# A change to a kernel

A Trainium2 kernel in Tile. Each change is traced through the code before it is run; then its result is given, and at the end why.

## The inputs

From the reference program:

~~~python
D_MODEL = 1024
BATCH = 1
SEQ = 1024
DEPTH = 1
HEAD_DIM = 64
DSA_HEADS = 8
DSA_WIDTH = DSA_HEADS * HEAD_DIM
IDX_HEADS = 8
IDX_DIM = 32
TOPK_MAX = 256
DIFF_HEADS = 4
DIFF_DIM = 64
DIFF_VDIM = 2 * DIFF_DIM
DIFF_QK_WIDTH = DIFF_HEADS * 2 * DIFF_DIM
DIFF_WIDTH = DIFF_HEADS * DIFF_VDIM
DIFF_SUBLN_EPS = 1e-5
N_BRANCH = 2
ROPE_THETA = 500000.0
ROT_FRACTION = 4
ROT_DIM_HEAD = HEAD_DIM // ROT_FRACTION
ROT_DIM_IDX = IDX_DIM // ROT_FRACTION
Q_BLOCK = 128
FFN_MULT = 256
D_FF = -(-8 * D_MODEL // (3 * FFN_MULT)) * FFN_MULT
NORM_EPS = 1e-6
IN_SPLITS = (
    DSA_WIDTH,
    DSA_WIDTH,
    DSA_WIDTH,
    IDX_HEADS * IDX_DIM,
    IDX_DIM,
    IDX_HEADS,
    DIFF_QK_WIDTH,
    DIFF_QK_WIDTH,
    DIFF_WIDTH,
    N_BRANCH * D_MODEL,
)
D_IN = sum(IN_SPLITS)
kernel_name = 'hybrid_dsa_diffattn_gated_block'
_drawn_inputs = setup_inputs
def setup_inputs(seed: int = 0) -> dict:
    key = jax.random.key(seed)
    ks = jax.random.split(key, 20)
    f32 = jnp.float32
    def normal(k, shape, std):
        return jax.random.normal(k, shape, dtype=f32) * std
    def gain(k, shape):
        return 1.0 + normal(k, shape, 0.02)
    return {
        'x': normal(ks[0], (BATCH, SEQ, D_MODEL), 1.0),
        'positions': jnp.broadcast_to(jnp.arange(SEQ, dtype=jnp.int32), (BATCH, SEQ)),
        'norm_mix_g': gain(ks[1], (DEPTH, D_MODEL)),
        'w_in': normal(ks[2], (DEPTH, D_MODEL, D_IN), D_MODEL ** -0.5),
        'idx_k_norm_g': gain(ks[3], (DEPTH, IDX_DIM)),
        'idx_k_norm_b': normal(ks[4], (DEPTH, IDX_DIM), 0.02),
        'diff_lambda_q1': normal(ks[5], (DEPTH, DIFF_DIM), 0.1),
        'diff_lambda_k1': normal(ks[6], (DEPTH, DIFF_DIM), 0.1),
        'diff_lambda_q2': normal(ks[7], (DEPTH, DIFF_DIM), 0.1),
        'diff_lambda_k2': normal(ks[8], (DEPTH, DIFF_DIM), 0.1),
        'diff_subln_g': gain(ks[9], (DEPTH, DIFF_VDIM)),
        'gate_b': normal(ks[10], (DEPTH, N_BRANCH * D_MODEL), 0.02),
        'w_branch_dsa': normal(ks[11], (DEPTH, DSA_WIDTH, D_MODEL), DSA_WIDTH ** -0.5),
        'w_branch_diff': normal(ks[12], (DEPTH, DIFF_WIDTH, D_MODEL), DIFF_WIDTH ** -0.5),
        'w_out': normal(ks[13], (DEPTH, D_MODEL, D_MODEL), D_MODEL ** -0.5),
        'norm_ffn_g': gain(ks[14], (DEPTH, D_MODEL)),
        'w_ffn_in': normal(ks[15], (DEPTH, D_MODEL, 2 * D_FF), D_MODEL ** -0.5),
        'w_ffn_out': normal(ks[16], (DEPTH, D_FF, D_MODEL), D_FF ** -0.5),
        'norm_final_g': gain(ks[17], (D_MODEL,)),
    }
def setup_inputs(seed=0):
    import zlib
    import numpy as np
    out = dict(_drawn_inputs(seed))
    spreads = {}
    factors = {'norm_mix_g': 2.824,
     'idx_k_norm_g': 8.0,
     'idx_k_norm_b': 8.0,
     'diff_lambda_q1': 8.0,
     'diff_lambda_k2': 3.304,
     'diff_subln_g': 5.651,
     'gate_b': 8.0,
     'norm_ffn_g': 4.165,
     'norm_final_g': 2.872}
    for name, (base, spread) in spreads.items():
        noise = np.random.default_rng([zlib.crc32(name.encode()), seed]).standard_normal(out[name].shape)
        drawn = base * np.exp(spread * noise) if base else spread * noise
        out[name] = __import__('jax').numpy.asarray(drawn.astype(out[name].dtype))
    for name, factor in factors.items():
        out[name] = (out[name] * factor).astype(out[name].dtype)
    return out
~~~

## The kernel

This version passes the check below. Parts that the changes do not touch are left out, as marked.

~~~python
import math
from contextlib import ExitStack
import concourse.bass as bass
import concourse.tile as tile
from concourse import mybir
from concourse._compat import with_exitstack
F32 = mybir.dt.float32
F32R = mybir.dt.float32r
BF = mybir.dt.bfloat16
I32 = mybir.dt.int32
AF = mybir.ActivationFunctionType
OP = mybir.AluOpType
AX = mybir.AxisListType
PSUM = bass.MemoryType.PSUM
DRAM = bass.MemoryType.DRAM
P = 128
S = 1024
D = 1024
NT = S // P
KC = D // P
F = 2816
NF = F // P
N_TOP = 256
LAM_INIT = 0.8 - 0.6 * math.exp(-0.3 * 0)
EPS = 1e-6
SUB_EPS = 1e-5
# ... lines 27 to 29 left out
FREQ = [1.0, 0.1939227432012558, 0.03760603070259094, 0.007292664609849453,
        0.0014142135623842478, 0.00027424818836152554, 5.3182957344688475e-05,
        1.0313385246263351e-05]
def _pi_parts():
    v, parts = 2.0 * math.pi, []
    for _ in range(4):
        e = math.floor(math.log2(v)) - 7
        p = math.floor(v / 2.0 ** e) * 2.0 ** e
        parts.append(p)
# ... lines 39 to 52 stand in the diff
        return ps.tile([P, 4, P], F32, name="tr")
    def big_bank():
        return ps.tile([P, 2, 512], F32, name="big")
    ident = const.tile([P, P], F32, name="ident")
    identb = const.tile([P, P], BF, name="identb")
    caus = const.tile([P, P], F32, name="caus")
    causb = const.tile([P, P], BF, name="causb")
# ... lines 60 to 62 left out
    G.affine_select(ident, ident, pattern=[[-1, P]], compare_op=OP.is_equal, fill=0.0, base=0,
                    channel_multiplier=1)
    G.affine_select(caus, zero, pattern=[[-1, P]], compare_op=OP.is_ge, fill=NEG, base=0,
                    channel_multiplier=1)
    V.tensor_copy(identb, ident)
    V.tensor_copy(causb, caus)
    def column(src, n, name):
        t = const.tile([P, n], F32, name=name)
        nc.sync.dma_start(t, src)
        return t
    def row(src, n, name, pool=const):
        t = pool.tile([P, n], F32, name=name)
        nc.sync.dma_start(t, bass.AP(tensor=src.tensor, offset=src.offset, ap=[[0, P], [1, n]]))
        return t
    nhalf = const.tile([P, NT], F32, name="nhalf")
    G.memset(nhalf, -0.5)
    def rsqrt(dst, ssq, n, eps):
        k = ssq.shape[-1]
        v = small.tile([P, NT], F32, name="rs_v")
        V.tensor_scalar(v[:, :k], ssq, 1.0 / n, eps, op0=OP.mult, op1=OP.add)
        G.tensor_tensor(dst, v[:, :k], nhalf[:, :k], op=OP.pow)
# ... lines 84 to 142 stand in the diff
    PASS = ((0, 0), (1, 0), (0, 1))
    class Weights:
        def __init__(self, pool, raw, n, tag=""):
            self.pool, self.raw, self.n, self.tag = pool, raw, n, tag
        def get(self, src, lo_eng=G, tag="", n=None):
            w = src.shape[-1]
            raw = self.pool.tile([P, 1024], F32, name="raw", bufs=self.raw)
            nc.sync.dma_start(raw[:, :w], src)
            hi = self.pool.tile([P, 1024], F32R, name="whi" + tag, bufs=n or self.n)
            lo = self.pool.tile([P, 1024], F32R, name="wlo" + tag, bufs=n or self.n)
            split(hi[:, :w], lo[:, :w], raw[:, :w], lo_eng)
            return hi, lo
    def norm(pool, xt, grow, **kw):
        h = pool.tile([P, D], F32, **(kw or {"name": "h"}))
        sq = small.tile([P, 1], F32, name="ssq")
        A.activation(h, xt, AF.Square, accum_out=sq)
        r = small.tile([P, 1], F32, name="rstd")
        rsqrt(r, sq, D, EPS)
        V.scalar_tensor_tensor(h, xt, r, grow, op0=OP.mult, op1=OP.mult)
        return h
    def to_T(h, hi, lo):
        for q in range(2):
            pt = tr_bank()
# ... lines 166 to 169 left out
    def halves(i):
        ext = (i + 1) * P
        return (1, ext) if ext <= 512 else (2, ext // 2)
    ph = ExitStack()
    bs = ExitStack()
    bp = bs.enter_context(tc.tile_pool(name="bias", bufs=1, side="right"))
    bias = [bp.tile([P, (i + 1) * P], BF, name=f"bias{i}") for i in range(NT)]
    for i in range(2):
        if i:
            G.memset(bias[i][:, :i * P], 0.0)
        V.tensor_copy(bias[i][:, i * P:], caus)
    hp = ph.enter_context(tc.tile_pool(name="hT", bufs=1))
    hT = [hp.tile([P, KC, S], F32R, name="hT_hi"), hp.tile([P, KC, S], F32R, name="hT_lo")]
# ... lines 183 to 203 stand in the diff
        for k in range(KC):
            for a, b in PASS:
                T.matmul(pt[:, :296], lhsT=hT[a][:, k, t * P:(t + 1) * P],
# ... lines 207 to 245 stand in the diff
                A.activation(q4, ix[:, g * P:(g + 1) * P].rearrange("p (h d) -> p h d", h=4)
                             [:, :, None, :].to_broadcast([P, 4, 4, 32]), AF.Copy)
                tr = tr_bank()
                for j in range(4):
                    T.transpose(tr[:, j, :], q4[:, j].rearrange("p a b -> p (a b)"), ident)
                A.activation(qst[:, 4 * g:4 * g + 4, :], tr, AF.Copy)
                V.tensor_sub(qst[64:128, 4 * g:4 * g + 4, :], tr[64:128],
                             qst[64:128, 4 * g:4 * g + 4, :].bitcast(F32))
            nh, w = halves(t)
# ... lines 255 to 286 left out
    def pump(us, lg):
        debt["us"] += us
        for _ in range(lg):
            c = next(lg_it, None)
            if c is None:
                break
            debt["us"] -= c
        while debt["us"] > 0:
            c = next(tk_it, None)
            if c is None:
                debt["us"] = 0.0
                break
            debt["us"] -= c
    with tc.tile_pool(name="xin", bufs=2) as xp:
        xts = {}
        def load_x(i):
            xts[i] = xp.tile([P, D], F32, name="xt")
            nc.sync.dma_start(xts[i], x[i * P:(i + 1) * P, :])
        load_x(0)
        grow = row(g_mix, D, "grow", xp)
# ... lines 307 to 314 stand in the diff
                hs[i + 1] = norm(xp, xts[i + 1], grow)
# ... lines 316 to 354 stand in the diff
                n = 0
# ... lines 356 to 393 stand in the diff
        pump(10.2, 0)
    pump(1000.0, 0)
    ph.close()
    at = ExitStack()
    W2 = Weights(at.enter_context(tc.tile_pool(name="w2", bufs=1)), 2, 4)
    op_ = at.enter_context(tc.tile_pool(name="oT", bufs=1))
    oT = [op_.tile([P, 4, S], F32R, name="oT_hi"), op_.tile([P, 4, S], F32R, name="oT_lo")]
# ... lines 401 to 429 stand in the diff
        n = max(w, 256)
        sp_ = big_bank()
        for u in range(nh):
            for j, kk_ in enumerate((kh_, kl_)):
                last = j == 1 and not (causal and u == nh - 1)
                T.matmul(sp_[:, u, :n], lhsT=q[:, t * P:(t + 1) * P], rhs=kk_[:, u * w:u * w + n],
                         start=j == 0, stop=last)
# ... lines 437 to 450 stand in the diff
        return at_
    def pv(at_, t, v):
        o = mm_bank()
        for c in range(t + 1):
            T.matmul(o[:, :P], lhsT=at_[:, c, :], rhs=v[:, c, :], start=c == 0, stop=c == t)
        return o
    def finish_T(o_rows, chunk, scale):
        for half in range(2):
            tr = tr_bank()
            for j in range(4):
                T.transpose(tr[:, j, :], o_rows[:, half * 4 + j, :], ident)
            tf = tr.rearrange("p a b -> p (a b)")
            hi, lo = (o[:, chunk, half * 512:half * 512 + 512] for o in oT)
# ... lines 464 to 477 left out
        return bt.rearrange("p a b -> p (a b)")
    class Unit:
        pass
    rows_of = {}
    def rows_tile(key):
# ... lines 483 to 523 stand in the diff
            if u.h == 2:
                u.wb.extend(W2.get(w_bdiff[k]) for k in range(4))
    def dsa_A(u):
        sv, nh = scores(maps[1, u.m], u.t, False)
        ms = ap_.tile([P, S], F32, name="ms", bufs=2)
        msv = ms[:, :u.ext].rearrange("p (u w) -> p u w", u=nh)
        mx = small.tile([P, 1], F32, name="mx")
# ... lines 531 to 548 stand in the diff
            bt = branch(u.wb, c)
            gt = ap_.tile([P, S], F32, name="gt")
            nc.sync.dma_start(gt, gate_dr[8 + c])
            V.tensor_mul(gt, bt, gt)
            nc.sync.dma_start(mb_dr[c], gt)
        if u.last and u.m % 2 == 1:
            finish_T(rows_of.pop((1, u.h)), u.h, None)
        if u.last and u.m == 1:
            wa.extend(W2.get(w_bdsa[k]) for k in range(4))
    units, wbd, wa = [], [], []
    for h in range(4):
        st = Unit()
        for j, t in enumerate(ORDER):
# ... lines 562 to 568 stand in the diff
            u = Unit()
# ... lines 570 to 595 stand in the diff
        def fetch_o(n):
            if n < 8 and n not in wot:
                wot[n] = W3.get(w_out[n // 2, n % 2])
        def load_gate(c):
            gt = mw.tile([P, S], F32, name="gt")
            mb = mw.tile([P, S], F32, name="mb")
# ... lines 602 to 605 left out
        for c in range(KC):
            if c + 1 < KC:
                gts[c + 1] = load_gate(c + 1)
            gt, mb = gts.pop(c)
# ... lines 610 to 612 left out
            for half, act in enumerate((actA, actB)):
                split(act[0][:, c, :], act[1][:, c, :], gt[:, half * 512:half * 512 + 512], V)
            if c >= 4:
                fetch_o(c - 4)
    at.close()
    fx = ctx.enter_context(tc.tile_pool(name="fx", bufs=1))
    x2 = [fx.tile([P, D], F32, name=f"x2_{i}") for i in range(NT)]
# ... lines 620 to 625 stand in the diff
        def h2_T(i):
            act = actC if i < 4 else actA
            sl = slice(i % 4 * P, i % 4 * P + P)
            to_T(hq.pop(i), act[0][:, :, sl], act[1][:, :, sl])
        for q in range(4):
            for i in range(NT):
                act = actA if i < 4 else actB
                pt = mm_bank()
# ... lines 634 to 639 left out
                        n += 1
                sl = slice(q * 256, q * 256 + 256)
                V.tensor_add(x2[i][:, sl], pt[:, :256], x2[i][:, sl])
                if q == 3:
# ... lines 644 to 677 stand in the diff
                for j, w in enumerate((wg_, wu)):
                    n = 0
                    for k in range(KC):
                        for a, b in PASS:
                            T.matmul(gu[:, j, :], lhsT=w[b][:, k * P:(k + 1) * P],
                                     rhs=h2[u][a][:, k, :], start=n == 0, stop=n == 23)
                            n += 1
                    if j == 0:
                        si = fa.tile([P, 512], F32, name="si")
# ... lines 687 to 704 stand in the diff
        return np.asarray(i[n])
    def cols(v):
        return np.ascontiguousarray(np.asarray(v).reshape(-1, P).T)
    def moving(w, n, m):
        c = w.shape[1] // n
        return np.ascontiguousarray(
            w.reshape(-1, m, P, c, n).transpose(3, 0, 2, 1, 4).reshape(c, -1, P, m * n))
    def station(w):
        c = w.shape[1] // P
        return np.ascontiguousarray(
            w.reshape(-1, P, c, P).transpose(2, 1, 0, 3).reshape(c, P, -1))
    w = f("w_in")[0]
    a = {}
# ... lines 718 to 724 stand in the diff
    a["ikb"] = np.ascontiguousarray(f("idx_k_norm_b")[0])
    a["lams"] = np.concatenate([f(f"diff_lambda_{n}")[0] for n in ("q1", "k1", "q2", "k2")])
    a["sub_g"] = cols(f("diff_subln_g")[0])
    a["gate_b"] = cols(f("gate_b")[0])
    a["w_bdsa"] = np.ascontiguousarray(f("w_branch_dsa")[0].reshape(4, P, D))
    a["w_bdiff"] = np.ascontiguousarray(f("w_branch_diff")[0].reshape(4, P, D))
    a["w_out"] = moving(f("w_out")[0], 256, 4)
    a["g_ffn"] = np.ascontiguousarray(f("norm_ffn_g")[0])
    a["w_ffi"] = station(f("w_ffn_in")[0])
# ... lines 734 to 740 stand in the diff
    from concourse.bass_utils import run_bass_kernel_spmd as _run
    nc = _bacc.Bacc("TRN2", target_bir_lowering=False, num_devices=1)
    lay = _layout(inputs)
    arrays, args = {}, []
    for name in _ORDER:
        v = lay[name]
        arrays[f"in_{name}_dram"] = v
        args.append(nc.dram_tensor(f"in_{name}_dram", v.shape, mybir.dt.from_np(v.dtype),
                                   kind="ExternalInput").ap())
    args.append(nc.dram_tensor("out_0_dram", (S, D), F32, kind="ExternalOutput").ap())
# ... lines 751 to 754 left out
~~~

## The check

Each version is built for the chip and then run in the instruction-level simulator with its race detector on. The run must end, and the outputs must be finite and agree with the reference within bounds. A version can fail by a data race, a semaphore race, a deadlock, NaN or inf, wrong values, a read of memory that it has not written, or a refusal by the build. The simulator fills memory that was never written with NaN and refuses most reads of bytes that still belong to an earlier tile. Tile gives a tile its slot at its first write; tiles of one tag take their slots in the order in which the code first writes them, while other ready work may be reordered; a deadlock over slots is found when the kernel is built.

## Change 1, to the kernel above

~~~diff
--- before.py
+++ after.py
@@ -39,14 +39,14 @@
         v -= p
     return parts
 @with_exitstack
-def block_kernel(ctx, tc, x, pos, g_mix, w_qkv, w_idx, w_gate, ikg, ikb, lams, sub_g, gate_b,
+def block_kernel(ctx, tc, x, pos, g_mix, w_qk, w_v, q_scale, w_idx, w_gate, ikg, ikb, lams, sub_g, gate_b,
                  w_bdsa, w_bdiff, w_out, g_ffn, w_ffi, w_ffo, g_fin, out):
     nc = tc.nc
     V, A, G, T = nc.vector, nc.scalar, nc.gpsimd, nc.tensor
     const = ctx.enter_context(tc.tile_pool(name="const", bufs=1))
     dram = ctx.enter_context(tc.tile_pool(name="scratch", bufs=1, space=DRAM))
     ps = ctx.enter_context(tc.tile_pool(name="ps", bufs=2, space=PSUM))
-    small = ctx.enter_context(tc.tile_pool(name="small", bufs=12))
+    small = ctx.enter_context(tc.tile_pool(name="small", bufs=10))
     def mm_bank():
         return ps.tile([P, 512], F32, name="mm")
     def tr_bank():
@@ -84,59 +84,8 @@
     def split(hi, lo, src, lo_eng):
         A.activation(hi, src, AF.Copy)
         lo_eng.tensor_sub(lo, src, hi.bitcast(F32))
-    posi = const.tile([P, NT], I32, name="posi")
-    nc.sync.dma_start(posi, pos)
-    gb = column(gate_b, 16, "gb")
-    sg = column(sub_g, 1, "sg")
-    V.tensor_scalar(sg, sg, 1.0 - LAM_INIT, None, op0=OP.mult)
-    kg = row(ikg, 32, "kg")
-    kb = row(ikb, 32, "kb")
-    lam_t = row(lams, 256, "lam_t")
-    posf = const.tile([P, NT], F32, name="posf")
-    V.tensor_copy(posf, posi)
-    csH = const.tile([P, NT, 2, 8], F32, name="csH")
-    snH = const.tile([P, NT, 2, 8], F32, name="snH")
-    csI = const.tile([P, NT, 2, 4], F32, name="csI")
-    snI = const.tile([P, NT, 2, 4], F32, name="snI")
-    MAGIC = 1.5 * 2.0 ** 23
-    with tc.tile_pool(name="rope", bufs=1) as rp:
-        ang = rp.tile([P, NT, 8], F32, name="ang")
-        kk = rp.tile([P, NT, 8], F32, name="kk")
-        kh = rp.tile([P, NT, 8], F32, name="kh")
-        sn = rp.tile([P, NT, 8], F32, name="sn")
-        cs = rp.tile([P, NT, 8], F32, name="cs")
-        for f in range(8):
-            V.tensor_scalar(ang[:, :, f], posf, FREQ[f], None, op0=OP.mult)
-        V.tensor_scalar(kk, ang, 1.0 / (2.0 * math.pi), None, op0=OP.mult)
-        V.tensor_scalar(kk, kk, MAGIC, None, op0=OP.add)
-        V.tensor_scalar(kk, kk, -MAGIC, None, op0=OP.add)
-        V.tensor_scalar(kh, kk, 4096.0 * MAGIC, None, op0=OP.add)
-        V.tensor_scalar(kh, kh, -4096.0 * MAGIC, None, op0=OP.add)
-        V.tensor_sub(kk, kk, kh)
-        for c in _pi_parts():
-            V.scalar_tensor_tensor(ang, kh, -c, ang, op0=OP.mult, op1=OP.add)
-            V.scalar_tensor_tensor(ang, kk, -c, ang, op0=OP.mult, op1=OP.add)
-        V.tensor_scalar(ang, ang, 3.1415925, -3.1415925, op0=OP.min, op1=OP.max)
-        A.activation(sn, ang, AF.Sin)
-        A.activation(cs, ang, AF.Abs)
-        V.tensor_scalar(cs, cs, -1.0, math.pi / 2, op0=OP.mult, op1=OP.add)
-        A.activation(cs, cs, AF.Sin)
-        for j in range(2):
-            V.tensor_copy(csH[:, :, j, :], cs)
-            V.tensor_copy(csI[:, :, j, :], cs[:, :, 0:8:2])
-            V.tensor_scalar(snH[:, :, j, :], sn, 2.0 * j - 1.0, None, op0=OP.mult)
-            V.tensor_scalar(snI[:, :, j, :], sn[:, :, 0:8:2], 2.0 * j - 1.0, None, op0=OP.mult)
-    nlam = const.tile([P, 1], F32, name="nlam")
-    lsc = const.tile([P, 2, 64], F32, name="lsc")
-    lsm = const.tile([P, 2], F32, name="lsm")
-    lv = lam_t.rearrange("p (a b c) -> p a b c", a=2, b=2)
-    V.tensor_mul(lsc, lv[:, :, 0, :], lv[:, :, 1, :])
-    V.tensor_reduce(lsm, lsc, axis=AX.X, op=OP.add)
-    A.activation(lsm, lsm, AF.Exp)
-    V.tensor_sub(nlam, lsm[:, 1:2], lsm[:, 0:1])
-    V.tensor_scalar(nlam, nlam, -LAM_INIT, None, op0=OP.add)
-    qk_hi = [dram.tile([4, P, S], F32, name=f"qkh{g}") for g in range(4)]
-    qk_lo = [dram.tile([4, P, S], F32, name=f"qkl{g}") for g in range(4)]
+    qk_hi = [dram.tile([64, 16, S], F32, name=f"qkh{g}") for g in range(2)]
+    qk_lo = [dram.tile([64, 16, S], F32, name=f"qkl{g}") for g in range(2)]
     v_dr = [dram.tile([NT, P, 512], F32, name=f"vdr{g}") for g in range(2)]
     gate_dr = [dram.tile([P, S], F32, name=f"gdr{c}") for c in range(16)]
     mb_dr = [dram.tile([P, S], F32, name=f"mbdr{c}") for c in range(KC)]
@@ -183,21 +132,22 @@
     kst_p = ph.enter_context(tc.tile_pool(name="work", bufs=1))
     work = {i: kst_p.tile([P, (i + 1) * P], F32, name=f"score{i}") for i in range(2, NT)}
     wp1 = ph.enter_context(tc.tile_pool(name="w1", bufs=1))
-    W = Weights(wp1, 3, 4)
-    def rope(eng, pool, xv, tabs, half):
+    W = Weights(wp1, 2, 4)
+    def rope(eng, pool, xv, tabs, half, **kw):
         x1, x2 = xv[..., 0:half], xv[..., half:2 * half]
         shp = list(x1.shape)
-        a = pool.tile([shp[0], 2] + shp[1:], F32, name="rope_a")
-        b = pool.tile([shp[0], 2] + shp[1:], F32, name="rope_b")
+        a = pool.tile([shp[0], 2] + shp[1:], F32, name="rope_a", **kw)
+        b = pool.tile([shp[0], 2] + shp[1:], F32, name="rope_b", **kw)
         eng.tensor_mul(a[:, 0], x1, tabs[0])
         eng.tensor_mul(a[:, 1], x2, tabs[1])
         eng.tensor_mul(b[:, 0], x2, tabs[2])
         eng.tensor_mul(b[:, 1], x1, tabs[3])
         eng.tensor_add(x1, a[:, 0], b[:, 0])
         eng.tensor_add(x2, a[:, 1], b[:, 1])
-    ip = ph.enter_context(tc.tile_pool(name="idx", bufs=2))
+    late = ExitStack()
+    ip = late.enter_context(tc.tile_pool(name="idx", bufs=2))
     kst = ip.tile([P, S], F32R, name="kst", bufs=1)
-    IX = {}
+    IX = ip.tile([P, NT, 296], F32, name="ix", bufs=1)
     def idx_proj(t):
         pt = mm_bank()
         n = 0
@@ -207,39 +157,42 @@
                          rhs=wi[k // 2][b][:, (k % 2) * 296:(k % 2) * 296 + 296],
                          start=n == 0, stop=n == 23)
                 n += 1
-        ix = IX[t] = ip.tile([P, 296], F32, name="ix", bufs=NT)
-        A.activation(ix, pt[:, :296], AF.Copy)
-        kx = ix[:, 256:288]
-        mu = small.tile([P, 1], F32, name="mu")
+        A.activation(IX[:, t, :], pt[:, :296], AF.Copy)
+    def idx_keys(rp):
+        kx = IX[:, :, 256:288]
+        bc = [P, NT, 32]
+        mu = small.tile([P, NT], F32, name="mu")
         V.tensor_reduce(mu, kx, axis=AX.X, op=OP.add)
-        V.tensor_scalar(mu, mu, -1.0 / 32, None, op0=OP.mult)
-        V.tensor_scalar(kx, kx, mu, None, op0=OP.add)
-        kj = ip.tile([P, 32], F32, name="kj")
-        kvar = small.tile([P, 1], F32, name="kvar")
-        A.activation(kj, kx, AF.Square, accum_out=kvar)
-        kr = small.tile([P, 1], F32, name="krs")
+        V.tensor_scalar(mu, mu, 1.0 / 32, None, op0=OP.mult)
+        V.tensor_sub(kx, kx, mu[:, :, None].to_broadcast(bc))
+        kj = sp.tile([P, 512], F32, name="xx", bufs=4)[:, :256].rearrange("p (t d) -> p t d", t=NT)
+        V.tensor_mul(kj, kx, kx)
+        kvar = small.tile([P, NT], F32, name="kvar")
+        V.tensor_reduce(kvar, kj, axis=AX.X, op=OP.add)
+        kr = small.tile([P, NT], F32, name="krs")
         rsqrt(kr, kvar, 32, EPS)
-        V.tensor_scalar(kx, kx, kr, None, op0=OP.mult)
-        V.tensor_mul(kx, kx, kg)
-        V.tensor_add(kx, kx, kb)
-        tabs = [tb[:, t, j:j + 1, :].to_broadcast([P, 9, 4]) for tb in (csI, snI) for j in range(2)]
-        rope(V, ip, ix[:, 0:288].rearrange("p (m d) -> p m d", d=32), tabs, 4)
-        V.tensor_scalar(ix[:, 288:296], ix[:, 288:296], 1.0 / 16, None, op0=OP.mult)
-        k4 = ip.tile([P, 4, 32], F32, name="k4")
-        V.tensor_copy(k4, ix[:, None, 256:288].to_broadcast([P, 4, 32]))
-        return k4
-    def idx_post(t, k4):
+        V.tensor_mul(kx, kx, kr[:, :, None].to_broadcast(bc))
+        V.tensor_mul(kx, kx, kg[:, None, :].to_broadcast(bc))
+        V.tensor_add(kx, kx, kb[:, None, :].to_broadcast(bc))
+        tabs = [tb[:, :, j:j + 1, :].to_broadcast([P, NT, 9, 4]) for tb in (csI, snI) for j in range(2)]
+        rope(V, rp, IX[:, :, 0:288].rearrange("p t (m d) -> p t m d", d=32), tabs, 4)
+        V.tensor_scalar(IX[:, :, 288:296], IX[:, :, 288:296], 1.0 / 16, None, op0=OP.mult)
+    def idx_kT(g):
+        k4 = ip.tile([P, 4, 4, 32], F32, name="q4", bufs=1)
+        A.activation(k4, IX[:, 4 * g:4 * g + 4, None, 256:288].to_broadcast([P, 4, 4, 32]), AF.Copy)
         tr = tr_bank()
-        T.transpose(tr[:, 0, :], k4.rearrange("p a b -> p (a b)"), ident)
-        ksl = kst[:, t * P:(t + 1) * P]
-        A.activation(ksl, tr[:, 0, :], AF.Copy)
+        for j in range(4):
+            T.transpose(tr[:, j, :], k4[:, j].rearrange("p a b -> p (a b)"), ident)
+        ksl = kst[:, g * 512:(g + 1) * 512]
+        tf = tr.rearrange("p a b -> p (a b)")
+        A.activation(ksl, tf, AF.Copy)
         for q0 in (32, 96):
-            V.tensor_sub(ksl[q0:q0 + 32], tr[q0:q0 + 32, 0, :], ksl[q0:q0 + 32].bitcast(F32))
+            V.tensor_sub(ksl[q0:q0 + 32], tf[q0:q0 + 32], ksl[q0:q0 + 32].bitcast(F32))
     ready = {"t": 1}
     def logits_gen():
         for t in range(2, NT):
             ext = (t + 1) * P
-            ix = IX[t]
+            ix = IX[:, t, :]
             qst = ip.tile([P, 8, P], F32R, name="qst")
             for g in range(2):
                 q4 = ip.tile([P, 4, 4, 32], F32, name="q4", bufs=1)
@@ -307,8 +260,7 @@
         load_x(1)
         hs = {0: norm(xp, xts[0], grow)}
         wi = [W.get(w_idx[j], V if j % 2 else G) for j in range(4)]
-        k4 = {}
-        for i in range(NT + 2):
+        for i in range(NT + 1):
             if i + 2 < NT:
                 load_x(i + 2)
             if i + 1 < NT:
@@ -316,39 +268,134 @@
             if i < NT:
                 to_T(hs.pop(i), hT[0][:, :, i * P:(i + 1) * P], hT[1][:, :, i * P:(i + 1) * P])
             if 0 <= i - 1 < NT:
-                k4[i - 1] = idx_proj(i - 1)
-            if 0 <= i - 2 < NT:
-                idx_post(i - 2, k4.pop(i - 2))
-    sp = ph.enter_context(tc.tile_pool(name="stage", bufs=2))
-    srcs = [w_qkv[g, j] for g in range(12) for j in range(2)] + [w_gate[c] for c in range(16)]
+                idx_proj(i - 1)
+        posi = const.tile([P, NT], I32, name="posi")
+        nc.sync.dma_start(posi, pos)
+        gb = column(gate_b, 16, "gb")
+        sg = column(sub_g, 1, "sg")
+        V.tensor_scalar(sg, sg, 1.0 - LAM_INIT, None, op0=OP.mult)
+        qs = column(q_scale, 1, "qs")
+        kg = row(ikg, 32, "kg")
+        kb = row(ikb, 32, "kb")
+        lam_t = row(lams, 256, "lam_t")
+    posf = const.tile([P, NT], F32, name="posf")
+    V.tensor_copy(posf, posi)
+    sp = late.enter_context(tc.tile_pool(name="stage", bufs=2))
+    tabT = [sp.tile([P, S], F32, name=f"tab{j}", bufs=1) for j in range(2)]
+    csI = const.tile([P, NT, 2, 4], F32, name="csI")
+    snI = const.tile([P, NT, 2, 4], F32, name="snI")
+    MAGIC = 1.5 * 2.0 ** 23
+    with tc.tile_pool(name="rope", bufs=1, side="right") as rp:
+        ang = rp.tile([P, NT, 8], F32, name="ang")
+        kk = rp.tile([P, NT, 8], F32, name="kk")
+        kh = rp.tile([P, NT, 8], F32, name="kh")
+        sn = rp.tile([P, NT, 8], F32, name="sn")
+        cs = rp.tile([P, NT, 8], F32, name="cs")
+        for f in range(8):
+            V.tensor_scalar(ang[:, :, f], posf, FREQ[f], None, op0=OP.mult)
+        V.tensor_scalar(kk, ang, 1.0 / (2.0 * math.pi), None, op0=OP.mult)
+        V.tensor_scalar(kk, kk, MAGIC, None, op0=OP.add)
+        V.tensor_scalar(kk, kk, -MAGIC, None, op0=OP.add)
+        V.tensor_scalar(kh, kk, 4096.0 * MAGIC, None, op0=OP.add)
+        V.tensor_scalar(kh, kh, -4096.0 * MAGIC, None, op0=OP.add)
+        V.tensor_sub(kk, kk, kh)
+        for c in _pi_parts():
+            V.scalar_tensor_tensor(ang, kh, -c, ang, op0=OP.mult, op1=OP.add)
+            V.scalar_tensor_tensor(ang, kk, -c, ang, op0=OP.mult, op1=OP.add)
+        V.tensor_scalar(ang, ang, 3.1415925, -3.1415925, op0=OP.min, op1=OP.max)
+        A.activation(sn, ang, AF.Sin)
+        A.activation(cs, ang, AF.Abs)
+        V.tensor_scalar(cs, cs, -1.0, math.pi / 2, op0=OP.mult, op1=OP.add)
+        A.activation(cs, cs, AF.Sin)
+        for j in range(2):
+            V.tensor_copy(csI[:, :, j, :], cs[:, :, 0:8:2])
+            V.tensor_scalar(snI[:, :, j, :], sn[:, :, 0:8:2], 2.0 * j - 1.0, None, op0=OP.mult)
+        for j, src in enumerate((cs, sn)):
+            for g in range(2):
+                wide = sp.tile([P, 512], F32, name="xx", bufs=4).rearrange("p (t a b) -> p t a b", t=4, a=8)
+                V.tensor_copy(wide, src[:, 4 * g:4 * g + 4, :, None].to_broadcast([P, 4, 8, 16]))
+                tr = tr_bank()
+                for i in range(4):
+                    T.transpose(tr[:, i, :], wide[:, i].rearrange("p a b -> p (a b)"), ident)
+                A.activation(tabT[j][:, g * 512:(g + 1) * 512], tr.rearrange("p a b -> p (a b)"), AF.Copy)
+        idx_keys(rp)
+    nlam = const.tile([P, 1], F32, name="nlam")
+    lsc = const.tile([P, 2, 64], F32, name="lsc")
+    lsm = const.tile([P, 2], F32, name="lsm")
+    lv = lam_t.rearrange("p (a b c) -> p a b c", a=2, b=2)
+    V.tensor_mul(lsc, lv[:, :, 0, :], lv[:, :, 1, :])
+    V.tensor_reduce(lsm, lsc, axis=AX.X, op=OP.add)
+    A.activation(lsm, lsm, AF.Exp)
+    V.tensor_sub(nlam, lsm[:, 1:2], lsm[:, 0:1])
+    V.tensor_scalar(nlam, nlam, -LAM_INIT, None, op0=OP.add)
+    srcs = []
+    for br in range(2):
+        srcs += [w_qk[br, c] for c in range(8)]
+    srcs += [w_v[g, j] for g in range(4) for j in range(2)] + [w_gate[c] for c in range(16)]
     wt = {}
     def fetch(n):
         if n < len(srcs) and n not in wt:
             wt[n] = W.get(srcs[n])
+    def chunk_mm(dst, w, u):
+        n = 0
+        for k in range(KC):
+            for a, b in PASS:
+                T.matmul(dst, lhsT=w[b][:, k * P:(k + 1) * P], rhs=hT[a][:, k, u * 512:(u + 1) * 512],
+                         start=n == 0, stop=n == 23)
+                n += 1
+    def store(br, c, u, hi, lo):
+        for t, dr in ((hi, qk_hi), (lo, qk_lo)):
+            nc.sync.dma_start(dr[br].rearrange("d m s -> (d m) s")[c * P:(c + 1) * P, u * 512:(u + 1) * 512],
+                              t.bitcast(F32))
+    def st_tiles():
+        return sp.tile([P, 512], F32R, name="st_hi", bufs=3), sp.tile([P, 512], F32R, name="st_lo", bufs=3)
     fetch(0)
     fetch(1)
-    post = []
-    def qk_post(slot, gg, s, xe):
-        tr = tr_bank()
-        for p in range(2):
-            for tt in range(2):
-                T.transpose(tr[:, 2 * p + tt, :], xe[:, tt, p * P:(p + 1) * P], ident)
-        hi = sp.tile([P, 2, 2 * P], F32R, name="st_hi")
-        lo = sp.tile([P, 2, 2 * P], F32R, name="st_lo")
-        split(hi, lo, tr.rearrange("p (a b) c -> p a (b c)", a=2), V)
-        for src, dst in ((hi, qk_hi[slot]), (lo, qk_lo[slot])):
-            nc.sync.dma_start(dst[2 * gg:2 * gg + 2].rearrange("c p s -> p c s")
-                              [:, :, s * 256:(s + 1) * 256], src.bitcast(F32))
-    def run_post():
-        while post:
-            f, a = post.pop(0)
-            f(*a)
-    for g in range(12):
-        kind, gg = g // 2, g % 2
+    extra = [lambda: idx_kT(0), lambda: idx_kT(1)]
+    def fill(us):
+        if extra:
+            extra.pop(0)()
+        else:
+            pump(us, 2)
+    for br in range(2):
+        w0 = 8 * br
+        for u in range(2):
+            fetch(w0 + 2 + u)
+            xx = []
+            for c in range(2):
+                pt = mm_bank()
+                chunk_mm(pt, wt[w0 + c], u)
+                xx.append(sp.tile([P, 512], F32, name="xx", bufs=4))
+                A.activation(xx[c], pt, AF.Copy, scale=qs[:, 0:1])
+                fill(4.4)
+            ct, st = (tb[:, u * 512:(u + 1) * 512] for tb in tabT)
+            ra = sp.tile([P, 512], F32, name="ra", bufs=1)
+            rb = sp.tile([P, 512], F32, name="rb", bufs=1)
+            G.tensor_mul(ra, xx[0], ct)
+            G.tensor_mul(rb, xx[1], st)
+            G.tensor_sub(ra, ra, rb)
+            G.tensor_mul(xx[1], xx[1], ct)
+            G.tensor_mul(xx[0], xx[0], st)
+            G.tensor_add(xx[1], xx[1], xx[0])
+            for c, o in enumerate((ra, xx[1])):
+                hi, lo = st_tiles()
+                split(hi, lo, o, V)
+                store(br, c, u, hi, lo)
+        for c in range(2, 8):
+            fetch(w0 + c + 2)
+            for u in range(2):
+                pt = mm_bank()
+                chunk_mm(pt, wt[w0 + c], u)
+                hi, lo = st_tiles()
+                A.activation(hi, pt, AF.Copy, scale=qs[:, 0:1])
+                V.scalar_tensor_tensor(lo, pt, qs[:, 0:1], hi.bitcast(F32), op0=OP.mult, op1=OP.subtract)
+                store(br, c, u, hi, lo)
+                fill(4.4)
+    for g in range(4):
+        w0 = 16 + 2 * g
         for s in range(4):
             if s % 2 == 0:
-                fetch(2 * g + 2 + s // 2)
-            w2 = [wt[2 * g], wt[2 * g + 1]]
+                fetch(w0 + 2 + s // 2)
             pt = mm_bank().rearrange("p (a b) -> p a b", a=2)
             for tt in range(2):
                 t = 2 * s + tt
@@ -356,38 +403,45 @@
                 for k in range(KC):
                     for a, b in PASS:
                         T.matmul(pt[:, tt, :], lhsT=hT[a][:, k, t * P:(t + 1) * P],
-                                 rhs=w2[k // 4][b][:, (k % 4) * 256:(k % 4) * 256 + 256],
+                                 rhs=wt[w0 + k // 4][b][:, (k % 4) * 256:(k % 4) * 256 + 256],
                                  start=n == 0, stop=n == 23)
                         n += 1
-            xe = sp.tile([P, 2, 256], F32, name="xe", bufs=3)
-            if kind in (2, 5):
-                A.activation(xe, pt, AF.Copy)
-                nc.sync.dma_start(v_dr[kind // 3][2 * s:2 * s + 2].rearrange("c p d -> p c d")
-                                  [:, :, gg * 256:(gg + 1) * 256], xe)
-                pump(5.0, 2)
-                run_post()
-            else:
-                slot = {0: 0, 1: 1, 3: 2, 4: 3}[kind]
-                A.activation(xe, pt, AF.Copy, scale=0.125 if slot % 2 == 0 else 1.0)
-                tabs = [tb[:, 2 * s:2 * s + 2, j:j + 1, :].to_broadcast([P, 2, 4, 8])
-                        for tb in (csH, snH) for j in range(2)]
-                rope(G, sp, xe.rearrange("p a (m d) -> p a m d", d=64), tabs, 8)
-                pump(4.4, 2)
-                run_post()
-                post.append((qk_post, (slot, gg, s, xe)))
-        del wt[2 * g], wt[2 * g + 1]
-    run_post()
+            xe = sp.tile([P, 512], F32, name="xx", bufs=4).rearrange("p (a b) -> p a b", a=2)
+            A.activation(xe, pt, AF.Copy)
+            nc.sync.dma_start(v_dr[g // 2][2 * s:2 * s + 2].rearrange("c p d -> p c d")
+                              [:, :, g % 2 * 256:(g % 2 + 1) * 256], xe)
+            fill(5.0)
+    pump(0.0, 100)
+    late.close()
+    sp = ph.enter_context(tc.tile_pool(name="gst", bufs=2))
+    stk = bs.enter_context(tc.tile_pool(name="stk", bufs=4, side="right"))
+    def load_map(br, m):
+        q = stk.tile([P, S], F32R, name="qs")
+        kh_ = stk.tile([P, S], F32R, name="khs")
+        kl_ = stk.tile([P, S], F32R, name="kls")
+        for j in range(2):
+            rows = slice(j * 64, j * 64 + 64)
+            nc.sync.dma_start(q[rows].bitcast(F32), (qk_lo if j else qk_hi)[br][:, m, :])
+            nc.sync.dma_start(kh_[rows].bitcast(F32), qk_hi[br][:, 8 + m, :])
+            nc.sync.dma_start(kl_[rows].bitcast(F32), qk_lo[br][:, 8 + m, :])
+        return q, kh_, kl_
+    def load_v(br, pr):
+        v = stk.tile([P, NT, P], F32, name="vt", bufs=2)
+        nc.sync.dma_start(v, v_dr[br].rearrange("c p d -> p c d")[:, :, pr * P:(pr + 1) * P])
+        return v
+    maps, vals = {}, {}
+    def load_head(br, h):
+        if (br, h) in vals or h >= 4:
+            return
+        for m in range(2):
+            maps[br, 2 * h + m] = load_map(br, 2 * h + m)
+        vals[br, h] = load_v(br, h)
+    load_head(0, 0)
     for c in range(16):
         fetch(24 + c + 2)
-        w = wt.pop(24 + c)
         gt = big_bank()
-        n = 0
-        for k in range(KC):
-            for a, b in PASS:
-                for u in range(2):
-                    T.matmul(gt[:, u, :], lhsT=w[b][:, k * P:(k + 1) * P],
-                             rhs=hT[a][:, k, u * 512:(u + 1) * 512], start=n == 0, stop=n == 23)
-                n += 1
+        for u in range(2):
+            chunk_mm(gt[:, u, :], wt[24 + c], u)
         ge = sp.tile([P, S], F32, name="ge")
         A.activation(ge, gt.rearrange("p a b -> p (a b)"), AF.Sigmoid, bias=gb[:, c:c + 1])
         nc.sync.dma_start(gate_dr[c], ge)
@@ -401,29 +455,6 @@
     at1 = ExitStack()
     ap_ = at1.enter_context(tc.tile_pool(name="att", bufs=2))
     ORDER = (7, 0, 6, 1, 5, 2, 4, 3)
-    def load_map(br, m):
-        pr, od = m // 2, m % 2
-        rows = slice(od * 64, od * 64 + 64)
-        q = ap_.tile([P, S], F32R, name="qs", bufs=4)
-        kh_ = ap_.tile([P, S], F32R, name="khs", bufs=4)
-        kl_ = ap_.tile([P, S], F32R, name="kls", bufs=4)
-        nc.sync.dma_start(q[0:64].bitcast(F32), qk_hi[2 * br][pr, rows])
-        nc.sync.dma_start(q[64:128].bitcast(F32), qk_lo[2 * br][pr, rows])
-        for j in range(2):
-            nc.sync.dma_start(kh_[j * 64:j * 64 + 64].bitcast(F32), qk_hi[2 * br + 1][pr, rows])
-            nc.sync.dma_start(kl_[j * 64:j * 64 + 64].bitcast(F32), qk_lo[2 * br + 1][pr, rows])
-        return q, kh_, kl_
-    def load_v(br, pr):
-        v = ap_.tile([P, NT, P], F32, name="vt")
-        nc.sync.dma_start(v, v_dr[br].rearrange("c p d -> p c d")[:, :, pr * P:(pr + 1) * P])
-        return v
-    maps, vals = {}, {}
-    def load_head(br, h):
-        if (br, h) in vals or h >= 4:
-            return
-        vals[br, h] = load_v(br, h)
-        for m in range(2):
-            maps[br, 2 * h + m] = load_map(br, 2 * h + m)
     def scores(mp, t, causal):
         q, kh_, kl_ = mp
         nh, w = halves(t)
@@ -437,14 +468,14 @@
         if causal:
             T.matmul(sp_[:, nh - 1, w - P:w], lhsT=identb, rhs=causb, start=False, stop=True)
         return sp_[:, :nh, :w], nh
-    def transposed(pm, t):
+    def transposed(pm, t, on_act):
         at_ = ap_.tile([P, NT, P], F32, name="pT", bufs=2)
         for c0 in range(0, t + 1, 4):
             n = min(4, t + 1 - c0)
             tr = tr_bank()
             for c in range(n):
                 T.transpose(tr[:, c, :], pm[:, (c0 + c) * P:(c0 + c + 1) * P], ident)
-            if c0 == 0:
+            if c0 in on_act:
                 A.activation(at_[:, c0:c0 + n, :], tr[:, :n, :], AF.Copy)
             else:
                 V.tensor_copy(at_[:, c0:c0 + n, :], tr[:, :n, :])
@@ -483,41 +514,43 @@
         if key not in rows_of:
             rows_of[key] = ap_.tile([P, NT, P], F32, name="oh")
         return rows_of[key]
-    def diff_A(u):
+    def diff_Q(u, m):
+        sv, nh = scores(maps[0, 2 * u.h + m], u.t, True)
+        mx = small.tile([P, 1], F32, name="mx")
+        V.tensor_reduce(mx, sv, axis=AX.XY, op=OP.max, negate=True)
+        pm = ap_.tile([P, S], F32, name=f"pm{m}", bufs=3 - m)
+        sm = small.tile([P, 1], F32, name="sm")
+        A.activation(pm[:, :u.ext].rearrange("p (u w) -> p u w", u=nh), sv, AF.Exp, bias=mx,
+                     accum_out=sm)
+        u.pm.append(pm)
+        u.sm.append(sm)
+    def diff_A0(u):
         u.pm, u.sm = [], []
-        for m in range(2):
-            sv, nh = scores(maps[0, 2 * u.h + m], u.t, True)
-            mx = small.tile([P, 1], F32, name="mx")
-            V.tensor_reduce(mx, sv, axis=AX.XY, op=OP.max, negate=True)
-            pm = ap_.tile([P, S], F32, name="pm", bufs=5)
-            sm = small.tile([P, 1], F32, name="sm")
-            A.activation(pm[:, :u.ext].rearrange("p (u w) -> p u w", u=nh), sv, AF.Exp, bias=mx,
-                         accum_out=sm)
-            u.pm.append(pm)
-            u.sm.append(sm)
-    def diff_B(u):
-        u.rc = small.tile([P, 2], F32, name="rc")
-        for m in range(2):
-            V.reciprocal(u.rc[:, m:m + 1], u.sm[m])
+        diff_Q(u, 0)
+    def diff_A1(u):
+        diff_Q(u, 1)
+    def diff_X(u):
+        u.rc = small.tile([P, 1], F32, name="rc")
+        V.reciprocal(u.rc, u.sm[0])
         cf = small.tile([P, 1], F32, name="cf")
-        V.tensor_mul(cf, u.sm[0], u.rc[:, 1:2])
-        V.tensor_mul(cf, cf, nlam)
+        V.reciprocal(cf, u.sm[1])
+        V.scalar_tensor_tensor(cf, u.sm[0], nlam, cf, op0=OP.mult, op1=OP.mult)
         p0, p1 = u.pm[0][:, :u.ext], u.pm[1][:, :u.ext]
         V.scalar_tensor_tensor(p0, p1, cf, p0, op0=OP.mult, op1=OP.add)
-        u.pT = transposed(u.pm[0], u.t)
+    def diff_B(u):
+        u.pT = transposed(u.pm[0], u.t, (0, 4))
     def diff_C(u):
         o = pv(u.pT, u.t, vals[0, u.h])
         ob = rows_tile((0, u.h))
-        A.activation(ob[:, u.t, :], o[:, :P], AF.Copy, scale=u.rc[:, 0:1])
-        jk = ap_.tile([P, P], F32, name="jk")
-        if u.first:
-            u.st.ssq = small.tile([P, NT], F32, name="ssq8")
-        A.activation(jk, ob[:, u.t, :], AF.Square, accum_out=u.st.ssq[:, u.t:u.t + 1])
+        A.activation(ob[:, u.t, :], o[:, :P], AF.Copy, scale=u.rc)
         if u.last:
+            jk = ap_.tile([P, NT, P], F32, name="jk", bufs=1)
+            G.tensor_mul(jk, ob, ob)
+            ssq = small.tile([P, NT], F32, name="ssq8")
+            V.tensor_reduce(ssq, jk, axis=AX.X, op=OP.add)
             rs = small.tile([P, NT], F32, name="rs8")
-            rsqrt(rs, u.st.ssq, P, SUB_EPS)
-            for t in range(NT):
-                V.tensor_scalar(ob[:, t, :], ob[:, t, :], rs[:, t:t + 1], None, op0=OP.mult)
+            rsqrt(rs, ssq, P, SUB_EPS)
+            G.tensor_mul(ob, ob, rs[:, :, None].to_broadcast([P, NT, P]))
     def diff_D(u):
         if u.last:
             finish_T(rows_of.pop((0, u.h)), u.h, sg[:, 0:1])
@@ -531,18 +564,18 @@
         V.tensor_tensor_reduce(msv, sv, bias[u.t].rearrange("p (u w) -> p u w", u=nh), 1.0,
                                FILL, OP.add, OP.max, accum_out=mx)
         V.tensor_scalar(mx, mx, -1.0, None, op0=OP.mult)
-        u.pm = ap_.tile([P, S], F32, name="pm", bufs=5)
+        u.pm = ap_.tile([P, S], F32, name="pm0", bufs=3)
         u.sm = small.tile([P, 1], F32, name="sm")
         A.activation(u.pm[:, :u.ext], ms[:, :u.ext], AF.Exp, bias=mx, accum_out=u.sm)
     def dsa_B(u):
-        u.rc = small.tile([P, 2], F32, name="rc")
-        V.reciprocal(u.rc[:, 0:1], u.sm)
-        u.pT = transposed(u.pm, u.t)
+        u.rc = small.tile([P, 1], F32, name="rc")
+        V.reciprocal(u.rc, u.sm)
+        u.pT = transposed(u.pm, u.t, (0,))
     def dsa_C(u):
         o = pv(u.pT, u.t, vals[1, u.h])
         lo = u.m % 2 * 64
         oa = rows_tile((1, u.h))
-        A.activation(oa[:, u.t, lo:lo + 64], o[:, lo:lo + 64], AF.Copy, scale=u.rc[:, 0:1])
+        A.activation(oa[:, u.t, lo:lo + 64], o[:, lo:lo + 64], AF.Copy, scale=u.rc)
     def dsa_D(u):
         if u.chunk is not None:
             c = u.chunk
@@ -562,7 +595,7 @@
             u = Unit()
             u.br, u.h, u.t, u.ext, u.st, u.first, u.last = 0, h, t, (t + 1) * P, st, j == 0, j == NT - 1
             u.wb = wbd
-            u.f = (diff_A, diff_B, diff_C, diff_D)
+            u.f = ((1, diff_X), (0, diff_A0), (2, diff_B), (0, diff_A1), (3, diff_C), (7, diff_D))
             units.append(u)
     for m in range(8):
         for j, t in enumerate(ORDER):
@@ -570,26 +603,28 @@
             u.br, u.m, u.h, u.t, u.ext, u.first, u.last = 1, m, m // 2, t, (t + 1) * P, j == 0, j == NT - 1
             u.wb = wbd
             u.chunk = j if m == 0 else None
-            u.f = (dsa_A, dsa_B, dsa_C, dsa_D)
+            u.f = ((0, dsa_A), (2, dsa_B), (3, dsa_C), (4, dsa_D))
             units.append(u)
-    LAG = (0, 1, 2, 3)
-    load_head(0, 0)
-    for i in range(len(units) + LAG[-1]):
+    for i in range(len(units) + 7):
         if i < len(units) and units[i].first:
             u = units[i]
             load_head(u.br, u.h)
             if u.br == 0 or u.m % 2 == 0:
                 load_head(*((u.br, u.h + 1) if u.h < 3 or u.br else (1, 0)))
-        for st_, lag in enumerate(LAG):
+        todo = []
+        for lag in range(8):
             if 0 <= i - lag < len(units):
-                units[i - lag].f[st_](units[i - lag])
+                u = units[i - lag]
+                todo += [(j + (u.br == 0 and 0), f, u) for j, (l, f) in enumerate(u.f) if l == lag]
+        for _, f, u in sorted(todo, key=lambda z: z[0]):
+            f(u)
     at1.close()
     bs.close()
     fr = ExitStack()
     acp = ctx.enter_context(tc.tile_pool(name="actAB", bufs=1, side="right"))
     actA = [acp.tile([P, KC, 512], F32R, name=f"actA{a}") for a in range(2)]
     actB = [acp.tile([P, KC, 512], F32R, name=f"actB{a}") for a in range(2)]
-    wo_s = ExitStack()
+    wo_s = ctx.enter_context(ExitStack())
     W3 = Weights(wo_s.enter_context(tc.tile_pool(name="wo", bufs=1, side="right")), 2, 4)
     with tc.tile_pool(name="mw", bufs=2) as mw:
         wot = {}
@@ -620,6 +655,10 @@
     actC = [fx.tile([P, KC, 512], F32R, name=f"actC{a}") for a in range(2)]
     for i in range(NT):
         nc.sync.dma_start(x2[i], x[i * P:(i + 1) * P, :])
+    wgu = {}
+    def fetch_g(n):
+        if n < 2 * NF and n not in wgu:
+            wgu[n] = W3.get(w_ffi[n // 2 + (n % 2) * NF])
     with tc.tile_pool(name="h2in", bufs=2) as xp:
         grow = row(g_ffn, D, "grow", xp)
         hq = {}
@@ -644,34 +683,34 @@
                     hq[i] = norm(xp, x2[i], grow)
                     if i:
                         h2_T(i - 1)
+                    if i in (1, 3):
+                        fetch_g(i // 2)
                 elif i in (2, 5):
                     fetch_o(2 * q + 2 + (i == 5))
         h2_T(NT - 1)
-    wo_s.close()
     h2 = (actC, actA)
     with tc.tile_pool(name="wf", bufs=1) as wf, tc.tile_pool(name="fa", bufs=2) as fa:
-        WF = Weights(wf, 3, 4)
-        wts = {}
-        def fetch_f(f):
-            if f < NF:
-                wts[f] = (WF.get(w_ffi[f]), WF.get(w_ffi[NF + f]))
+        WF = Weights(wf, 2, 2)
         def slot(f):
-            return [b.rearrange("p (s a) c -> p s (a c)", a=2)[:, f % 4, :] for b in actB]
-        def ffn_out(f, w, i, u):
+            return [b.rearrange("p (s a) c -> p s (a c)", a=2)[:, f % 3, :] for b in actB]
+        def ffn_out(items, i, u):
             pt = (mm_bank if u else tr_bank)()
             pt = pt if u else pt.rearrange("p a b -> p (a b)")
-            a_ = slot(f)
-            for n, (a, b) in enumerate(PASS):
-                T.matmul(pt, lhsT=a_[a][:, i * P:(i + 1) * P], rhs=w[b][:, u * 512:(u + 1) * 512],
-                         start=n == 0, stop=n == 2)
+            n = 0
+            for f, w in items:
+                a_ = slot(f)
+                for a, b in PASS:
+                    T.matmul(pt, lhsT=a_[a][:, i * P:(i + 1) * P], rhs=w[b][:, u * 512:(u + 1) * 512],
+                             start=n == 0, stop=n == 3 * len(items) - 1)
+                    n += 1
             sl = slice(u * 512, u * 512 + 512)
             V.tensor_add(x2[i][:, sl], pt, x2[i][:, sl])
-        fetch_f(0)
-        prev = None
+        done = []
         for f in range(NF):
-            fetch_f(f + 1)
-            wg_, wu = wts.pop(f)
-            todo = [(i, u) for i in range(NT) for u in range(2)] if prev else []
+            fetch_g(2 * f + 2)
+            fetch_g(2 * f + 3)
+            wg_, wu = wgu.pop(2 * f), wgu.pop(2 * f + 1)
+            todo = [(i, u) for i in range(NT) for u in range(2)] if done and f < NF - 1 else []
             sa = slot(f)
             for u in range(2):
                 gu = big_bank()
@@ -687,18 +726,29 @@
                         A.activation(si, gu[:, 0, :], AF.Silu)
                     for _ in range(4):
                         if todo:
-                            ffn_out(f - 1, prev, *todo.pop(0))
+                            ffn_out(done, *todo.pop(0))
                 sl = slice(u * 512, u * 512 + 512)
                 V.tensor_mul(si, gu[:, 1, :], si)
                 split(sa[0][:, sl], sa[1][:, sl], si, V)
-            prev = WF.get(w_ffo[f], tag="o", n=2)
-        grow = wf.tile([P, D], F32, name="raw", bufs=3)
+            if f < NF - 1:
+                done = []
+            done.append((f, WF.get(w_ffo[f])))
+        grow = wf.tile([P, D], F32, name="raw", bufs=2)
         nc.sync.dma_start(grow, bass.AP(tensor=g_fin.tensor, offset=g_fin.offset, ap=[[0, P], [1, D]]))
         for i in range(NT):
+            sq = small.tile([P, 2], F32, name="ssq2")
             for u in range(2):
-                ffn_out(NF - 1, prev, i, u)
-            h = norm(wf, x2[i], grow, name="raw", bufs=3)
-            nc.sync.dma_start(out[i * P:(i + 1) * P, :], h)
+                sl = slice(u * 512, u * 512 + 512)
+                ffn_out(done, i, u)
+                si = fa.tile([P, 512], F32, name="si")
+                A.activation(si, x2[i][:, sl], AF.Square, accum_out=sq[:, u:u + 1])
+            V.tensor_add(sq[:, 0:1], sq[:, 0:1], sq[:, 1:2])
+            r = small.tile([P, 1], F32, name="rstd")
+            rsqrt(r, sq[:, 0:1], D, EPS)
+            for u in range(2):
+                sl = slice(u * 512, u * 512 + 512)
+                V.scalar_tensor_tensor(x2[i][:, sl], x2[i][:, sl], r, grow[:, sl], op0=OP.mult, op1=OP.mult)
+                nc.sync.dma_start(out[i * P:(i + 1) * P, sl], x2[i][:, sl])
 def _layout(i):
     import numpy as np
     def f(n):
@@ -718,7 +768,13 @@
     a["x"] = np.ascontiguousarray(f("x")[0])
     a["pos"] = cols(f("positions")[0])
     a["g_mix"] = np.ascontiguousarray(f("norm_mix_g")[0])
-    a["w_qkv"] = moving(np.concatenate([w[:, 1832:3368], w[:, 0:1536]], axis=1), 256, 4)
+    qk = []
+    for lo in (1832, 0):
+        qk.append(station(np.ascontiguousarray(
+            w[:, lo:lo + 1024].reshape(D, 16, 64).transpose(0, 2, 1)).reshape(D, 1024)))
+    a["w_qk"] = np.stack(qk)
+    a["w_v"] = moving(np.concatenate([w[:, 2856:3368], w[:, 1024:1536]], axis=1), 256, 4)
+    a["q_scale"] = np.tile(np.repeat(np.float32([0.125, 1.0]), 8), 8).reshape(P, 1)
     a["w_idx"] = moving(w[:, 1536:1832], 296, 2)[0]
     a["w_gate"] = station(w[:, 3368:])
     a["ikg"] = np.ascontiguousarray(f("idx_k_norm_g")[0])
@@ -734,7 +790,7 @@
     a["w_ffo"] = np.ascontiguousarray(f("w_ffn_out")[0].reshape(NF, P, D))
     a["g_fin"] = np.ascontiguousarray(f("norm_final_g"))
     return a
-_ORDER = ["x", "pos", "g_mix", "w_qkv", "w_idx", "w_gate", "ikg", "ikb", "lams", "sub_g", "gate_b",
+_ORDER = ["x", "pos", "g_mix", "w_qk", "w_v", "q_scale", "w_idx", "w_gate", "ikg", "ikb", "lams", "sub_g", "gate_b",
           "w_bdsa", "w_bdiff", "w_out", "g_ffn", "w_ffi", "w_ffo", "g_fin"]
 def kernel(**inputs):
     import concourse.bacc as _bacc
~~~

### Trace

1. Hunks in order.
 - Signature: `w_qkv` becomes `w_qk, w_v, q_scale`; `small` goes from 12 to 10 bufs.
 - Constants and rope tables move later; DRAM `qkh/qkl` become `[64, 16, S]` for two branches.
 - `W` raw 3 to 2; `IX` is one `[P, NT, 296]` tile; `idx_keys` and `idx_kT` replace the per-tile work.
 - Projection: q/k are made transposed through `chunk_mm` (tags `xx`, `ra`, `rb`, `st_hi`, `st_lo`), v through `w_v`, then `late.close()`; pools `gst` and `stk` open, and `load_head(0, 0)` is early.
 - Attention: `pm0` (3), `pm1` (2), `pT` (2), `oh` (2); stages are per-branch lists of (lag, function), with loop range `len(units) + 7`.
 - FFN: `W3` stays open, `fetch_g`, `WF` raw 2 and n 2, slots `f % 3`, last two `f` accumulated together, split final norm.
 - Layout: `w_qk`, `w_v`, `q_scale`.

2. Layout against rotation. `reshape(D, 16, 64).transpose(0, 2, 1)` makes column `d*16 + m`. Chunk 0 is d 0..7, chunk 1 is d 8..15, with partition `(d%8)*16 + m`. The table tile `wide` is `[P, 4, 8, 16]`, so its transpose puts frequency f at partitions 16f..16f+15. The row layouts match. `ra = x1*c - x2*s` and `xx[1] = x2*c + x1*s`; the latter reads `xx[0]` after `ra` is formed, and `xx[0]` is overwritten only after its last plain read. `q_scale` repeats eight 0.125 then eight 1.0 per d, so m 0..7 are q and 8..15 are k. `load_map` reads `[:, m, :]` and `[:, 8 + m, :]`. Branch 0 starts at column 1832 (diff), v at 2856, which is 1832+1024. This holds.

3. Does weight prefetch overrun four `whi` slots? Trip br=0, u=0 holds 0 and 1 and fetches 2; u=1 fetches 3. At c=2, `fetch(4)` takes the slot of 0, whose last matmul was at u=1. At c=7, `fetch(9)` takes the slot of 5. The v loop at g=0 holds 16, 17 and fetches 18, 19; at g=3 it fetches 24, 25. Gate c=0 fetches 26 with 24 in use. Fine.

4. Are moved constants written before use? `kg`, `kb`, `qs`, `posi` and `lam_t` are loaded before `xin` closes and live in `const`. `csI`/`snI` are written before `idx_keys(rp)`; `sp` is bound before that call. `idx_kT(0)` and `idx_kT(1)` are the first two `fill` calls, before any `pump`, so `kst` is written before `logits_gen` runs. `mu` is now positive 1/32 with `tensor_sub`, equivalent to the old sign.

5. Space after `stk` opens, per partition: `stk` 3*4*4096 + 2*4096 = 57344; bias 36*256 = 9216; hT 65536; `work` 33*512 = 16896; w1 8192 + 32768 = 40960; `gst` 8192. Sum 198144, against roughly 212992. Constants and `small` add a few KiB; tiles in left-out lines prevent an exact total. No overflow shows.

6. Attention slots. At trip i, `pm0` of i-2 is still unread by `diff_B` when `diff_A0(i)` writes: i-2, i-1, i is three of three. `pm1`: `diff_X(i-1)` sorts ahead of `diff_A1(i)`, so two suffice. `pT`: B(i-2) is written before C(i-3) reads, two of two. At the branch change, i=32: `dsa_A(32)` takes a `pm0` with 30 and 31 live, again three. `small` tags: `rc` lives lags 1 to 3, well below 10. `oh`: head h+2 first written at 8(h+2)+3, head h drained at 8h+14. Two suffice.

7. `vt` has 2 slots. Head h+1 is loaded at i=8h while C of head h-1 runs until 8h+2. Is that a deadlock? The `pv` calls of those C stages need only `vals[0, h-1]`, `pT` and an `mm` bank, none of which depends on the new load, so the load waits and then proceeds. Closed by `o = pv(u.pT, u.t, vals[0, u.h])`.

8. What orders the diff output against its branch projection? Diff units are 0..31, dsa m=0 units are 32..39 with `u.chunk = j`. The D stages now differ: `(7, diff_D)` and `(4, dsa_D)`.
 - Unit 31 (h=3, last) runs `diff_D` at i = 38. Only there does `finish_T(rows_of.pop((0, u.h)), u.h, sg[:, 0:1])` write `oT[..][:, 3, :]`.
 - Unit 32 (chunk 0) runs `dsa_D` at i = 36, issuing `bt = branch(u.wb, c)`. Unit 33 runs it at i = 37.
 - At i = 38 unit 34's `dsa_D` has j=3 and `diff_D(31)` has j=5, so chunk 2 is also emitted first.
 Formerly both had lag 3: `diff_D(31)` at i=34, `dsa_D(32)` at 35, in the right order.

9. Could something else hold this back? The sort key is `j + (u.br == 0 and 0)`, which adds nothing. `u.wb` has its four weights since unit 23's `diff_D` at i=30, so `branch` does not fail on a short list. The body of `branch` is left out, but `w_bdiff` is `(4, P, D)`, one weight per 128-row chunk of the 512-wide diff output, and all four are gathered; the projection must contract oT chunks 0..3. Dependencies follow the order of emission, so the three early reads get no wait on a later write: the finish becomes a write after the read.

10. What is in `oT` chunk 3 at i=36? `oT` comes from `op_`, opened after `ph.close()`, and the only printed writer is `finish_T`, with chunks 0, 1, 2 done at i = 14, 22, 30. Chunk 3 has no write under this tile, so its bytes are unwritten or leftovers of the closed phase. The matmul for chunk 0 of the branch reads them.

11. Remaining: FFN. `fetch_g(0)`, `fetch_g(1)` during q=3 take the slots of w_out 4 and 5, finished at q=2; 6 and 7 remain. At f=0, fetching 2 and 3 takes 6 and 7 after their matmuls. `done` holds f=20 and f=21 at the end, slots 2 and 0, weights in two slots; `stop` falls at n=5. The final norm uses `sq[:, 0:1] + sq[:, 1:2]`, both written. Sound.

12. Ranking: the only fault found is the early branch projection of step 8, independent of schedule. It reads `oT` chunk 3 at i=36, before its first write at i=38. The simulator would meet it as a read of unwritten or another tile's bytes, ahead of any comparison of values.

Verdict before the run: it reads memory that it has not written, or goes out of bounds (chance of passing: 4 in 100).

### Result

The version read memory that it had not written, or went out of bounds.

~~~text
RuntimeError: Attempt to read data for sbuf tensor oT_hi_4693 (id: 613) accessed memory that's potentially conflicting with
  - hT_lo_129 (line 131, id: 21)
~~~

## Trying a fix

Steps 8 to 10 found this fault: `oT_hi_4693` is read in chunk 3 before its first write, and the conflicting bytes still belong to `hT_lo_129` of the closed `ph`. A repair must emit unit 31's `diff_D` before the first branch projection, which stands in unit 32's `dsa_D`; delaying `dsa_D` keeps the new `diff_D` lag.

~~~diff
--- before.py
+++ after.py
@@ -604,5 +604,5 @@
             u.wb = wbd
             u.chunk = j if m == 0 else None
-            u.f = ((0, dsa_A), (2, dsa_B), (3, dsa_C), (4, dsa_D))
+            u.f = ((0, dsa_A), (2, dsa_B), (3, dsa_C), (7, dsa_D))
             units.append(u)
     for i in range(len(units) + 7):
~~~

With both D stages at lag 7, `diff_D(31)` runs at i=38 and `dsa_D(32)` at 39, so chunk 3 is written first. The loop still reaches lag 7 of unit 95 at i=102. The last diff projection falls at 46, before `wa` is fetched and chunk 0 rewritten at 54. Two `oh` slots suffice: dsa head 0 drains at 54, head 2 starts at 67. The main risk is a later fault that this read hid. Chance of passing: 88 in 100.

The patched version passed the check.

The run confirms that this one line is enough in the simulator; the patched version was not run on a chip. It cures the fault: the projections now follow the write whose data they need. It gives up the shorter lag of `dsa_D`, whose `finish_T` calls also move three trips later although only the first three `u.chunk` projections needed the delay. `diff_D` keeps its lag, and no other printed place needs the same mend.

## Why change 1 failed

As step 9 says, dependencies follow the order of emission: a read is ordered only after writes emitted before it. A write emitted later waits for that read, and not the other way round. Before the change one shared lag for all D stages protected these lines, because unit order then was emission order. Separate lags removed that.

On a chip the code would feed leftover bytes of the closed phase into the first three chunks of the branch product, so the output would be wrong (not run).

The trace in hindsight. The verdict was right, and step 8 decided it: its sums for units 31 to 34 hold when recounted, the sort keys included. The message settles step 10's "unwritten or leftovers of the closed phase" as leftovers. Step 9 rested on the left-out body of `branch`, inferring from the four `w_bdiff` weights that all four chunks are contracted; the message and the passing patched version support that. The pass also agrees with steps 2 to 7 and 11 finding no other fault that the check would meet. Step 5's total was never complete, but the build found room.

To carry over. When pipeline stages get separate lags for each kind of unit, compute at each boundary between kinds the iteration of the last producer and of the first consumer of shared tiles, including the sort order within one iteration.
